# A change to a kernel

A Trainium2 kernel in raw Bass. Each change is traced through the code before it is run; then its result is given, and at the end why.

## The inputs

From the reference program:

~~~python
D_MODEL = 1024
BATCH = 1
SEQ = 512
DEPTH = 2
GRID_W = 64
CTX_LEN = 256
HEAD_DIM = 64
ATTN_HEADS = 8
KV_HEADS = 2
Q_PER_KV = ATTN_HEADS // KV_HEADS
ATTN_WIDTH = ATTN_HEADS * HEAD_DIM
KV_WIDTH = KV_HEADS * HEAD_DIM
WINDOW = 128
BLOCK = 128
FOURIER_GROUPS = 4
FOURIER_GROUP_DIM = 64
FOURIER_WIDTH = FOURIER_GROUPS * FOURIER_GROUP_DIM
CONV_GROUPS = 4
CONV_WIDTH = 256
CONV_TAPS = 3
MIX_WIDTH = ATTN_WIDTH + FOURIER_WIDTH + CONV_WIDTH
PROJ_SIZES = (ATTN_WIDTH, KV_WIDTH, KV_WIDTH, ATTN_WIDTH,
              FOURIER_WIDTH, FOURIER_WIDTH,
              CONV_WIDTH, CONV_WIDTH, CONV_WIDTH, CONV_WIDTH)
PROJ_WIDTH = 2 * ATTN_WIDTH + 2 * KV_WIDTH + 2 * FOURIER_WIDTH + 4 * CONV_WIDTH
ROPE_FREQS = HEAD_DIM // 4
ROPE_BASE = 10000.0
NORM_EPS = 1e-6
A_HEADS = 6
A_PAIRS = ((128, 1), (512, 4), (2048, 16))
B_HEADS = 4
B_QK_DIM = 32
B_V_DIM = 2 * B_QK_DIM
C_HEADS = 6
C_Q_LORA = 256
C_KV_LORA = 128
C_NOPE = 64
C_ROPE = 32
C_V = 64
ROPE_THETA = 10000.0
def setup_inputs(seed=0):
    out = dict(first_inputs(seed))
    for name, value in second_inputs(seed + 1).items():
        if name != "x":
            out[name + "_2"] = value
    return out
def setup_inputs(seed=0):
    import zlib
    import numpy as np
    out = dict(_drawn_inputs(seed))
    spreads = {}
    factors = {'b_mod': 2.918,
     'sink': 8.0,
     'conv_b': 8.0,
     'q_norm_g_2': 8.0,
     'kv_norm_g_2': 8.0,
     'diff_lambda_2': 7.142,
     'subln_g_2': 6.466}
    for name, (base, spread) in spreads.items():
        noise = np.random.default_rng([zlib.crc32(name.encode()), seed]).standard_normal(out[name].shape)
        drawn = base * np.exp(spread * noise) if base else spread * noise
        out[name] = __import__('jax').numpy.asarray(drawn.astype(out[name].dtype))
    for name, factor in factors.items():
        out[name] = (out[name] * factor).astype(out[name].dtype)
    return out
~~~

## The kernel

This version passes the check below. Parts that the changes do not touch are left out, as marked.

~~~python
from contextlib import ExitStack
import numpy as np
import concourse.bass as bass
from concourse import mybir
F32 = mybir.dt.float32
F32R = mybir.dt.float32r
ALU = mybir.AluOpType
ACT = mybir.ActivationFunctionType
AX_X = mybir.AxisListType.X
P = 128
D = 1024
KD = D // P
SEQ, CTX, DEPTH = 512, 256, 2
XT, CT = SEQ // P, CTX // P
TOK = SEQ + CTX
NT = XT + CT
HD = 64
# ... lines 18 to 21 left out
A_HEADS, B_HEADS, C_HEADS = 6, 4, 6
# ... lines 23 to 27 left out
UP_SLOT = 1
TILE = 2048
PIECE = 512
HALF = 1024
ROPE = 32
QC = HD + ROPE
class Signal:
    def __init__(self, nc, ctx, seen, name):
        self.sem = ctx.enter_context(nc.semaphore(name))
        self.seen = seen.setdefault(name, {})
        self.count = 0
    def nth(self, key, by=1):
        self.count += by
        self.seen[key] = self.count
        return by
    def name_latest(self, key):
        self.seen[key] = self.count
    def at(self, key):
        return self.seen.get(key, 1)
    def after(self, key):
        return self.sem, self.at(key)
def _constants():
# ... lines 50 to 65 left out
    c["rot"] = rotation(P, 16)
# ... lines 67 to 93 left out
    pick = np.zeros((2, A_HEADS + B_HEADS), f)
# ... lines 95 to 103 left out
def _program(nc, I, out, seen):
    ctx = ExitStack()
    with ctx:
        base = -(-nc.sbuf_base // 64) * 64
        names = {}
        def at(name, shape, off, dt=F32):
            n = 4 * int(np.prod(shape[1:]))
            assert base + off + n <= nc.sbuf_usable_end, (name, off, n)
            names[name] = (off, n)
            return nc.alloc_sbuf_tensor_at(name, shape, dt, offset=base + off)
        off = 0
        def put(name, shape, dt=F32):
# ... lines 116 to 124 left out
        rot = put("rot", [P, P])
# ... lines 126 to 139 left out
        table = put("table", [BUCKETS + 2, A_HEADS + B_HEADS])
# ... lines 141 to 199 left out
        qr = at("qr", [P, 2, SEQ], names["g_hi"][0] + 4 * C_HEADS * SEQ)
# ... lines 201 to 212 left out
        bq = put("bq", [P, 2 * B_HEADS, SEQ], F32R)
        bk = put("bk", [P, 2 * B_HEADS, SEQ], F32R)
        vb = put("vb", [P, XT, 256])
        strips = put("strips", [P, B_HEADS + A_HEADS - 1, SEQ])
        c_in = at("c_in", [P, XT, 416], names["strips"][0] + 4 * B_HEADS * SEQ)
# ... lines 218 to 223 left out
        vc = at("vc", [P, XT, 384], names["w_lo"][0] + 4 * TILE * UP_SLOT)
        sc2 = [at(f"sc2_{i}", [P, SEQ], names["w_hi"][0] + 4 * (TILE * UP_SLOT + SEQ * i)) for i in range(4)]
        sc2.append(at("sc2_4", [P, SEQ], names["w_lo"][0] + 4 * (TILE * UP_SLOT + XT * 384)))
# ... lines 227 to 238 left out
        rr = at("rr", [A_HEADS + B_HEADS, SEQ + P], uf_at)
        hot = at("hot", [BUCKETS + 2, SEQ + P], uf_at + 4 * (SEQ + P))
        junk = at("junk", [P, D], uf_at)
        ps = ctx.enter_context(nc.psum_tensor("ps", [P, 8, 512], F32))
        ps_flat = ps[:].rearrange("p b n -> p (b n)")
        row = nc.dram_tensor("bias_row", [A_HEADS + B_HEADS, SEQ + P], F32).ap()
        scratch = nc.dram_tensor("bias_rows", [A_HEADS + B_HEADS, P * (SEQ + P)], F32).ap()
# ... lines 246 to 280 left out
        s_mm = Signal(nc, ctx, seen, "mm")
# ... lines 282 to 291 left out
        s_proj = Signal(nc, ctx, seen, "proj")
# ... lines 293 to 300 left out
        s_roped = Signal(nc, ctx, seen, "roped")
        s_rot = Signal(nc, ctx, seen, "rot")
# ... lines 303 to 314 left out
        s_strips = Signal(nc, ctx, seen, "strips")
# ... lines 316 to 374 left out
        def second_tiles(l):
            y = DEPTH + l
            t = []
            for what, *cut in SECOND:
                if what == "up":
                    up = []
                    for k in range(2):
                        w = I["w_uq_2"][l][P * k:P * k + P, :].rearrange("p (h c) -> p h c", h=C_HEADS)
                        for at_col, a, e in ((0, HD, QC), (C_HEADS * ROPE, 0, HD)):
                            o, n = C_HEADS * QC * k + at_col, C_HEADS * (e - a)
                            up.append((lambda r, o=o, n=n: r[:, o:o + n].rearrange("p (h c) -> p h c", h=C_HEADS), w[:, :, a:e]))
                    w = I["w_ukv_2"][l].rearrange("p (h c) -> p h c", h=C_HEADS)
                    for g in range(2):
                        o, n = 2 * C_HEADS * QC + C_HEADS * HD * g, C_HEADS * HD
# ... lines 389 to 441 left out
        def width(what):
            if what[1] == "up":
                return 2 * C_HEADS * (QC + HD)
# ... lines 445 to 455 left out
        consts = [(rot[:], I["rot"]),
# ... lines 457 to 490 left out
                                  out=ao1[:, i, HD * h:HD * h + HD], sink=sinks[:, l * HEADS + h:l * HEADS + h + 1]))
            return u
        def strip(head):
            if head < A_HEADS - 1:
                return strips[:, B_HEADS + head, :]
            if head == A_HEADS - 1:
                return strips_g[:, 1, :]
            return strips[:, head - A_HEADS, :]
        SLOT_ORDER = (3, 0, 2, 1)
        EARLY = 8
        EARLY_AT = (0, 1, 2, 3, 4, 0, 2, 4)
        EARLY_AMONG = ((0, 1), (2,), (3,), (4,), (5,), (6,), (7,), ())
        assert len(EARLY_AT) == EARLY
        def units2():
            def unit(kind, h, i, q, k, v, mask, at_col):
                n = P * (i + 1)
                return dict(kind=kind, head=h, i=i, n=n, q=q[:, P * i:P * i + P], k=k[:, 0:n], vs=[v[:, j, HD * h:HD * h + HD] for j in range(i + 1)],
                            mask=mask[:, 384 - P * i:SEQ], col=at_col + HD * h, second=False, first=False)
            pairs, others = [], []
            for h in range(B_HEADS):
                for i in SLOT_ORDER:
                    two = [unit("b", h, i, bq[:, 2 * h + m, :], bk[:, 2 * h + m, :], vb, strip(A_HEADS + h), 384) for m in range(2)]
                    two[0]["first"], two[1]["second"] = True, True
                    pairs.append(two)
            for h in range(C_HEADS):
                others += [unit("c", h, i, qc[0:QC, h, :], kc[0:QC, h, :], vc, strips_g[:, 0, :], 640) for i in SLOT_ORDER]
            for h in range(A_HEADS):
                others += [unit("a", h, i, qa[:, h, :], ka[:, h // 2, :], va, strip(h), 0) for i in (SLOT_ORDER if h < A_HEADS - 1 else (3, 2, 1, 0))]
            u = [x for two in pairs[:EARLY // 2] for x in two]
            done = 0
            for n, two in enumerate(pairs[EARLY // 2:]):
                upto = (n + 1) * 34 // len(pairs[EARLY // 2:])
                u += two + others[done:upto]
                done = upto
            u += others[done:]
            ranks, seen_heads = [], set()
            for i, x in enumerate(u):
                x["rank"] = None
                if not x["first"]:
                    x["rank"] = len(ranks)
                    ranks.append(i)
                    x["opens"] = (x["kind"], x["head"]) not in seen_heads
                    seen_heads.add((x["kind"], x["head"]))
# ... lines 534 to 546 stand in the diff
            return UNITS[i]["rank"] if 0 <= i < len(UNITS) else None
        turn_step = {turns(step): step for step in range(STEPS)}
        last_of = {}
        for r, i in enumerate(RANKS):
            last_of[UNITS[i]["kind"], UNITS[i]["head"]] = r
        out_step = {what: turn_step[r + 3] if r + 3 <= LAST else STEPS for what, r in last_of.items()}
        B_DONE = max(out_step["b", h] for h in range(B_HEADS))
        chunk_heads = {k: [("a", 2 * k), ("a", 2 * k + 1)] if k < 3 else [("b", 2 * (k - 3)), ("b", 2 * (k - 3) + 1)] if k < 5
                       else [("c", 2 * (k - 5)), ("c", 2 * (k - 5) + 1)] for k in range(KD)}
        turn_at = {}
        for k in (5, 6, 7, 0, 1, 2):
            e = max(out_step[w] for w in chunk_heads[k])
            if e + 4 < STEPS:
                turn_at[e + 2] = k
        REST = [k for k in (0, 1, 3, 4, 2) if k not in turn_at.values()]
        AB = (4, 6, 1, 3, 4, 6)
        BB = {"bq": (1, 3), "bk": (5, 7)}
        CB = {"kn": (6, 1, 3), "qn": (0, 4, 6)}
        VCB = (2, 1, 3, 5)
        ROTB = (5, 7)
        TURNED = {}
        for step in range(STEPS):
            if turns(step) is not None:
                TURNED["unit", turns(step)] = T_BANKS[len(TURNED) % N_T]
            if step in turn_at:
                TURNED["chunk", turn_at[step]] = T_BANKS[len(TURNED) % N_T]
        def bank_of(y, what, t):
            if what == "h":
                return 2 * (t % 2)
            return 2 * ((t + 2) % 4) if y == DEPTH else 2 * t
        SIDES = (2, 3, 0, 1)
        EARLY1 = 4
        SIDE_STEPS = (10, 14, 18, 22)
        def score_at(i):
            return 0 if i < EARLY1 else 1024 * (i % 2)
        def slots(y):
            return sc, pt, 1024, (2, 1, 2, 4)
        block = ctx.enter_context(nc.Block())
        @block.sync
        def _(sp):
            for n, (what, loads, _) in enumerate(stream):
                if n >= RAW:
                    if stream[n - RAW][0] in FIRST:
# ... lines 590 to 604 left out
                if what == (0, "bc"):
                    sp.wait_ge(s_bias_row.sem, 16)
                    for h in range(A_HEADS + B_HEADS):
# ... lines 608 to 632 left out
        def _(pool):
# ... lines 634 to 655 left out
            for i, what in enumerate(splits):
# ... lines 657 to 661 left out
                if what[1:] == ("o", 0, 0):
                    R = slice(HD, QC)
                    pool.wait_ge(s_kr_parts.sem, s_kr_parts.at(what[0]))
                    pool.wait_ge(s_tile_lo.sem, s_tile_lo.at(splits[i - 1]))
                    pool.tensor_tensor(kc[R, 0, :], qr[R, 1, :], tmp_c[R, 1, :], ALU.add).then_inc(s_kr_all.sem, s_kr_all.nth((what[0], 0)))
# ... lines 667 to 674 left out
        def _(act):
# ... lines 676 to 805 left out
            for l in range(DEPTH):
# ... lines 807 to 810 left out
                def fm(what, c, func, dst, scale=1.0, which=range(parts)):
                    nonlocal n_fm
                    for part in which:
# ... lines 814 to 819 left out
                        act.activation(dst[:, a:a + n], ps[:, b, 0:n], func, scale=scale).then_inc(s_proj.sem, s_proj.nth((l, what, c, part)))
# ... lines 821 to 857 left out
                act.wait_ge(s_roped.sem, s_roped.at((l, 4)))
# ... lines 859 to 877 left out
                act.wait_ge(s_proj.sem, s_proj.at((l, ("ga", 1), 1, parts - 1)))
# ... lines 879 to 996 left out
            for l in range(DEPTH):
# ... lines 998 to 1000 left out
                for t in range(XT):
# ... lines 1002 to 1007 left out
                    act.activation(c_in[:, t, 384:416], ps[:, b, 384:416], ACT.Copy).then_inc(s_proj.sem, s_proj.nth((y, "kr", t)))
# ... lines 1009 to 1022 left out
                for g in range(2):
                    act.wait_ge(s_mm.sem, s_mm.at((y, "bv", 0, g)))
                    act.activation(vb[:, 2 * g:2 * g + 2, :].rearrange("p t c -> p (t c)"), ps[:, 2 * g, :], ACT.Copy).then_inc(s_proj.sem, s_proj.nth((y, "bv", 0, g)))
# ... lines 1026 to 1033 left out
                act.wait_ge(s_bias_rows.sem, 16 * (A_HEADS + B_HEADS))
                def load_strip(h, done):
                    act.dma_start(strip(h), scratch[h, P - 1:P - 1 + P * (SEQ + P - 1)].rearrange(
                        "(p n) -> p n", n=SEQ + P - 1)[:, 0:SEQ]).then_inc(done.sem, done.nth(y, 16))
                for h in range(B_HEADS):
                    load_strip(A_HEADS + h, s_strips_b)
                def a_out(i):
                    act.wait_ge(s_mm.sem, s_mm.at((y, "a", i)))
                    if i < 3:
                        act.activation(qa[0:HD, 2 * i, :], ps[0:HD, AB[i], :], ACT.Copy, scale=-HD ** -0.5).then_inc(s_proj.sem, s_proj.nth((y, "a half", i)))
                        act.activation(qa[HD:P, 2 * i + 1, :], ps[HD:P, AB[i], :], ACT.Copy, scale=-HD ** -0.5).then_inc(s_proj.sem, s_proj.nth((y, "a", i)))
                    else:
                        act.activation(ka[:, i - 3, :], ps[:, AB[i], :], ACT.Copy).then_inc(s_proj.sem, s_proj.nth((y, "a", i)))
                for j in range(3):
                    if j == 2:
                        for i in range(3):
                            act.wait_ge(s_lat.sem, s_lat.at((y, i)))
                            act.activation(cq_hi[:, i, :] if i < 2 else ckv_hi[:], tmp_c[:, i % 2, :], ACT.Copy).then_inc(s_hi.sem, s_hi.nth((y, "c", i)))
                    a_out(2 * j)
                    a_out(2 * j + 1)
                    split_next()
                def exp2(i):
                    u = UNITS[i]
                    p_ = probs_of(i)[:, 0:u["n"]]
                    total = small[:, 1, i % 8:i % 8 + 1] if u["second"] else sums[:, u["sum"]:u["sum"] + 1]
                    act.wait_ge(s_scored.sem, s_scored.at((y, i)))
                    act.activation(p_, p_, ACT.Exp, bias=small[:, 0, i % 8:i % 8 + 1], scale=-1.0,
                                   accum_out=total).then_inc(s_probs.sem, s_probs.nth((y, i)))
                act.wait_ge(s_lam_sums.sem, s_lam_sums.at(y))
                act.activation(lam[:, 2:4], lam[:, 0:2], ACT.Exp).then_inc(s_lam_exp.sem, s_lam_exp.nth(y))
                for i in range(EARLY - 4):
                    exp2(i)
                split_next()
                for t in range(XT):
                    exp2(EARLY - 4 + t)
                    act.wait_ge(s_mm.sem, s_mm.at((y, "av", 1, t)))
                    act.activation(va[:, t, :], ps[:, 2 * t + 1, 0:384], ACT.Copy).then_inc(s_proj.sem, s_proj.nth((y, "av", 1, t)))
                act.activation(qr[HD:QC, 1, :], ps[HD:QC, 2, :], ACT.Copy).then_inc(s_proj.sem, s_proj.nth((y, "kr")))
                act.dma_start(strips_g[:, 0, :], I["causal"]).then_inc(s_causal.sem, s_causal.nth(y, 16))
                for g, n in ((0, P), (1, HD)):
                    act.wait_ge(s_mm.sem, s_mm.at((y, "qr", g)))
                    act.activation(qr[0:n, g, :], ps[0:n, 4 * g, :], ACT.Copy, scale=-QC ** -0.5).then_inc(s_proj.sem, s_proj.nth((y, "qr", g)))
                for what, dst, scale in (("kn", kc, 1.0), ("qn", qc, -QC ** -0.5)):
                    for c in range(3):
# ... lines 1078 to 1086 stand in the diff
                        n = UNITS[RANKS[r]]["n"]
                        act.wait_ge(s_turned.sem, s_turned.at((y, r)))
# ... lines 1089 to 1095 stand in the diff
                    if step == 24:
                        split_next((0,))
                    if step == 26:
                        split_next((1,))
                    if step == B_DONE + 4:
                        root((y, "sub"), 0, 16)
                    if step - 1 in turn_at:
                        k = turn_at[step - 1]
                        act.wait_ge(s_aot.sem, s_aot.at((y, k)))
                        act.activation(g_hi[:, CHUNKS.index(k), :], ps[:, TURNED["chunk", k], :], ACT.Copy).then_inc(s_hi.sem, s_hi.nth((y, "m", k)))
                act.wait_ge(s_mixed.sem, s_mixed.at((y, LAST)))
                for i, w in enumerate(("ln1_g_2", "ln1_b_2")):
                    act.dma_start(ln1[:, i, :], I[w][l].partition_broadcast(P)).then_inc(s_ln.sem, s_ln.nth((y, 1), 16))
                for n, k in enumerate(REST):
                    act.wait_ge(s_aot.sem, s_aot.at((y, k)))
                    act.activation(g_hi[:, CHUNKS.index(k), :], ps[:, n % 4, :], ACT.Copy).then_inc(s_hi.sem, s_hi.nth((y, "m", k)))
                    if n == 1:
                        split_next()
                split_next()
                split_next()
                for t in range(2):
                    root((y, 1, t), t, 1)
                split_next()
                for t in range(2):
                    hi_rows(s_ht, y, "h", t)
                root((y, 1, 2), 2, 1)
                split_next()
                root((y, 1, 3), 3, 1)
                for t in (2, 3):
                    hi_rows(s_ht, y, "h", t)
                for j in range(FC):
                    act.wait_ge(s_mm.sem, s_mm.at((y, "gate", j)))
                    act.activation(tmp_f[:, j % 2, :], ps[:, 2 * ((j + 2) % 4), :], ACT.Silu).then_inc(s_silu.sem, s_silu.nth((y, j)))
                    act.wait_ge(s_glu.sem, s_glu.at((y, j)))
                    act.activation(hid_hi[:, j, :], tmp_f[:, 2 + j % 2, :], ACT.Copy).then_inc(s_hi.sem, s_hi.nth((y, "f", j)))
                    split_next()
                act.wait_ge(s_lo.sem, s_lo.at((y, "f", FC - 1)))
                act.wait_ge(s_hi.sem, s_hi.at((y, "f", FC - 1)))
                for i, w in enumerate(("ln2_g_2", "ln2_b_2")):
                    act.dma_start(ln2[:, i, :], I[w][l].partition_broadcast(P)).then_inc(s_ln.sem, s_ln.nth((y, 2), 16))
                for j in range(FC // 2 - 2):
                    split_next()
# ... lines 1138 to 1149 left out
        def _(pe):
# ... lines 1151 to 1166 left out
            def both_parts(pair, f):
                return f(pair[0]), f(pair[1])
# ... lines 1169 to 1290 left out
            def q0_rows(l, k):
# ... lines 1292 to 1294 left out
                for part, n, a in ((0, SEQ, 0), (1, CTX, SEQ))[0:2 - l]:
# ... lines 1296 to 1299 left out
                    for c in range(2):
                        b = 4 + 2 * part + c if l == 0 else 6 + c
                        if k == 0:
                            pe.wait_ge(*emptied[b])
                            emptied[b] = s_proj.after((l, ("q", 0), c, part))
# ... lines 1305 to 1345 left out
            for l in range(DEPTH):
# ... lines 1347 to 1384 left out
                fm(("q", 1), 0, w, s_proj)
# ... lines 1386 to 1388 left out
                fm(("q", 1), 1, w, s_proj)
                left((l, "q", 1))
                if l == 0:
# ... lines 1392 to 1395 left out
                    pe.matmul(ps[0:A_HEADS + B_HEADS, 6, :], table[:], hot[:, 0:SEQ], start=True, stop=True)
                    pe.matmul(ps[0:A_HEADS + B_HEADS, 7, 0:P], table[:], hot[:, SEQ:SEQ + P], start=True, stop=True).then_inc(s_rr_mm.sem, s_rr_mm.nth(0))
                w = begin((l, "kv"))
                if l == 0:
                    fm(("kv",), 0, w, s_proj, (0, 1))
                    fm(("kv",), 1, w, s_proj, (0, 1))
                else:
                    for part in range(2):
                        n_fm = 4
                        fm(("kv",), 0, w, s_proj, (part,))
                        fm(("kv",), 1, w, s_proj, (part,))
# ... lines 1407 to 1423 left out
                for part, t0, n in ((0, 0, XT), (1, XT, CT)):
                    pe.wait_ge(s_proj.sem, s_proj.at((l, ("kv",), 1, part)))
# ... lines 1426 to 1431 left out
                for what in ("gf", "zc", "bc", "cc", "gc"):
                    w = begin((l, what))
                    for c in range(2):
                        if n_rot < 5:
                            i, b = n_rot, 6 + n_rot % 2
                            pe.wait_ge(*emptied[b])
                            emptied[b] = s_roped.after((l, i))
                            pe.wait_ge(s_proj.sem, s_proj.at((l, ("q", i // 2), i % 2, 0) if i < 4 else (l, ("kv",), 0, 0)))
                            src = q1[:, i, 0:SEQ] if i < 4 else k1[:, 0:SEQ]
                            pe.matmul(ps[:, b, :], rot[:], src, start=True, stop=True).then_inc(s_rot.sem, s_rot.nth((l, i)))
# ... lines 1442 to 1445 left out
                        fm((what,), c, w, s_conv_t if what == "cc" else s_proj)
                    left((l, what))
                for j in range(2):
                    w = begin((l, "ga", j))
                    for c in range(2):
# ... lines 1451 to 1453 left out
                        fm(("ga", j), c, w, s_proj)
# ... lines 1455 to 1549 left out
            for l in range(DEPTH):
# ... lines 1551 to 1587 left out
                for g in range(2):
                    pe.wait_ge(*emptied[2 * g])
                    emptied[2 * g] = s_proj.after((y, "bv", 0, g))
# ... lines 1591 to 1597 left out
                for j in range(3):
                    w = begin((y, "a", j))
                    for c in range(2):
                        i = 2 * j + c
                        fm(AB[i], (y, "a", j), w, c, s_proj.after((y, "a", i)), (y, "a", i))
                    left((y, "a", j))
                    if j == 1:
                        for i, b in enumerate((5, 7, 0, 2)):
                            pe.wait_ge(*emptied[b])
                            emptied[b] = s_lo.after((y, "c", i)) if i < 3 else s_proj.after((y, "kr"))
                            for t in range(XT):
# ... lines 1609 to 1611 left out
                                    m = pe.transpose(ps[:, b, P * t:P * t + P], c_in[:, t, P * i:P * i + P], ident[:])
                                else:
                                    m = pe.transpose(ps[0:QC, b, P * t:P * t + P], c_in[:, t, 416 - QC:416], ident[:])
                            m.then_inc(s_lat_t.sem, s_lat_t.nth((y, i)))
                def score(i):
                    u, b = UNITS[i], S_BANKS[i % N_S]
                    pe.wait_ge(*emptied[b])
                    emptied[b] = s_scored.after((y, i))
                    if u["kind"] == "c":
                        pe.wait_ge(s_roped.sem, s_roped.at((y, 1)))
                        pe.wait_ge(s_kr_all.sem, s_kr_all.at((y, u["head"])))
                        pe.wait_ge(s_proj.sem, s_proj.at((y, "qn", 2, 1)))
                    if u["kind"] == "a":
                        pe.wait_ge(s_padded.sem, s_padded.at(y))
                    pe.matmul(ps[:, b, 0:u["n"]], u["q"], u["k"], start=True, stop=True).then_inc(s_scores.sem, s_scores.nth((y, i)))
                pe.wait_ge(s_b_lo.sem, s_b_lo.at((y, "bk", 1)))
                for kh in range(2):
                    w = both_parts(begin((y, "av", kh)), lambda r: r[:, 0:4 * 384].rearrange("p (k c) -> p k c", k=4))
                    for t in range(XT):
                        if kh == 0:
                            pe.wait_ge(*emptied[2 * t + 1])
                            emptied[2 * t + 1] = s_proj.after((y, "av", 1, t))
                        for k in range(4):
                            need((y, "av", kh), 384 * (k + 1))
                            m = mm3(ps[:, 2 * t + 1, 0:384], both_parts(G, lambda r: r[:, 4 * kh + k, P * t:P * t + P]),
                                    both_parts(w, lambda r: r[:, k, :]), kh == 0 and k == 0, kh == 1 and k == 3)
                        m.then_inc(s_mm.sem, s_mm.nth((y, "av", kh, t)))
                        for i in EARLY_AMONG[XT * kh + t]:
                            score(i)
                    left((y, "av", kh))
                w = begin((y, "up"))
                uq = both_parts(w, lambda r: r[:, 0:2 * C_HEADS * QC].rearrange("p (k c) -> p k c", k=2))
                ukv = both_parts(w, lambda r: r[:, 2 * C_HEADS * QC:2 * C_HEADS * QC + 2 * C_HEADS * HD])
                CQ, CKV = (cq_hi, cq_lo), (ckv_hi, ckv_lo)
                pe.wait_ge(s_lo.sem, s_lo.at((y, "c", 2)))
                def up_q(b, a, n, key):
                    pe.wait_ge(*emptied[b])
                    emptied[b] = s_proj.after((y, *key))
                    for k in range(2):
                        need((y, "up"), C_HEADS * QC * (k + 1))
                        m = mm3(ps[0:n, b, :], both_parts(uq, lambda r: r[:, k, a:a + n]),
                                both_parts(CQ, lambda r: r[:, k, :]), k == 0, k == 1)
# ... lines 1654 to 1659 stand in the diff
                    emptied[b] = s_proj.after((y, "kn", c, 1))
# ... lines 1661 to 1673 stand in the diff
                    emptied[b] = s_proj.after((y, "vc", t))
                    need((y, "up"), 2 * C_HEADS * (QC + HD))
                    mm3(ps[:, b, 0:C_HEADS * HD], both_parts(CKV, lambda r: r[:, P * t:P * t + P]),
                        both_parts(ukv, lambda r: r[:, C_HEADS * HD:2 * C_HEADS * HD]), True, True).then_inc(s_mm.sem, s_mm.nth((y, "vc", t)))
                left((y, "up"))
                def turn_chunk(k, b):
                    pe.wait_ge(*emptied[b])
                    emptied[b] = s_lo.after((y, "m", k))
                    if 3 <= k < 5:
                        pe.wait_ge(s_sub.sem, s_sub.at(y))
                    else:
                        pe.wait_ge(s_o_out.sem, s_o_out.at((y, max(last_of[w] for w in chunk_heads[k]))))
                    for t in range(XT):
                        m = pe.transpose(ps[:, b, P * t:P * t + P], ao[:, t, P * k:P * k + P], ident[:])
                    m.then_inc(s_aot.sem, s_aot.nth((y, k)))
                def mix(r):
                    u, b = UNITS[RANKS[r]], TURNED["unit", r]
                    pe.wait_ge(s_pt.sem, s_pt.at((y, r)))
                    if u["kind"] == "c":
                        pe.wait_ge(s_proj.sem, s_proj.at((y, "vc", XT - 1)))
# ... lines 1694 to 1700 stand in the diff
                        score(step)
                    r = turns(step)
                    if r is not None:
                        i, b = RANKS[r], TURNED["unit", r]
                        if UNITS[i]["second"]:
                            pe.wait_ge(s_paired.sem, s_paired.at((y, i)))
                        else:
                            pe.wait_ge(s_probs.sem, s_probs.at((y, i)))
                        pe.wait_ge(*emptied[b])
                        emptied[b] = s_o_out.after((y, r))
                        for j in range(len(UNITS[i]["vs"])):
                            m = pe.transpose(ps[:, b, P * j:P * j + P], probs_of(i)[:, P * j:P * j + P], ident[:])
                        m.then_inc(s_turned.sem, s_turned.nth((y, r)))
                        if r >= 2:
                            mix(r - 2)
                    if step in turn_at:
                        turn_chunk(turn_at[step], TURNED["chunk", turn_at[step]])
                mix(LAST - 1)
                mix(LAST)
                for n, k in enumerate(REST[:-1]):
                    turn_chunk(k, n % 4)
                for kh in (0, 1):
                    w = both_parts(begin((y, "o", 0, kh)), lambda r: r.rearrange("p (k c) -> p k c", k=4))
                    for t in range(XT):
                        if kh == 0:
                            pe.wait_ge(*emptied[4 + t])
                            emptied[4 + t] = s_resid.after((y, 1, 0, t))
                        for k in range(4):
                            need((y, "o", 0, kh), 512 * (k + 1))
                            if t == 0:
                                pe.wait_ge(s_lo.sem, s_lo.at((y, "m", CHUNKS[4 * kh + k])))
                            m = mm3(ps[:, 4 + t, :], both_parts(G, lambda r: r[:, 4 * kh + k, P * t:P * t + P]),
                                    both_parts(w, lambda r: r[:, k, :]), kh == 0 and k == 0, kh == 1 and k == 3)
                        m.then_inc(s_mm.sem, s_mm.nth((y, "o", 0, t) if kh else (y, "o part", 0, t)))
                        if kh == 0 and t == 0:
                            turn_chunk(REST[-1], (len(REST) - 1) % 4)
                    left((y, "o", 0, kh))
                ws = []
                for t, kh in paired():
                    if len(ws) == kh:
                        ws.append(both_parts(begin((y, "o", 1, kh)), lambda r: r.rearrange("p (k c) -> p k c", k=4)))
                    if kh == 0:
# ... lines 1743 to 1753 left out
                def half_rows(j, half, turned=None):
# ... lines 1755 to 1761 left out
                    for c, key in enumerate(("gate", "ffup")):
# ... lines 1763 to 1767 left out
                        if c == 0 and turned is not None:
# ... lines 1769 to 1812 left out
        def _(dve):
# ... lines 1814 to 1823 left out
            def attend(y, units, second):
# ... lines 1825 to 1834 left out
                def divide(st):
                    i = st - 2
# ... lines 1837 to 1839 left out
                def rows_out(st):
                    i = st - late
# ... lines 1842 to 1850 left out
                for st in range(2, len(units) + late):
                    if EARLY1 <= st < len(units):
                        dve.wait_ge(s_turned.sem, s_turned.at((y, st - n_b)))
                        scored(st)
                    if n_o > 1:
                        rows_out(st)
                    divide(st)
                    if n_o == 1:
                        rows_out(st)
                    second(st)
# ... lines 1861 to 1884 left out
            def summed_in(n):
# ... lines 1886 to 1888 left out
                if n < 6:
                    dve.wait_ge(s_proj.sem, s_proj.at((at_l, tuple(key), c, 1)))
# ... lines 1891 to 1916 left out
                                ALU.add).then_inc(s_mod_in.sem, s_mod_in.nth((0, "row", i)))
# ... lines 1918 to 1920 left out
                    dve.wait_ge(s_mod_in.sem, s_mod_in.at((0, "row", i)))
# ... lines 1922 to 1974 left out
            for l in range(DEPTH):
# ... lines 1976 to 1978 left out
                if l == 0:
# ... lines 1980 to 1983 left out
                    V.tensor_scalar(rr[:], ps_flat[0:A_HEADS + B_HEADS, 6 * 512:6 * 512 + SEQ + P], -1.0, None, ALU.mult).then_inc(s_rr.sem, s_rr.nth(0))
# ... lines 1985 to 2003 left out
                for i in range(5):
                    x_ = q1[:, i, 0:SEQ] if i < 4 else k1[:, 0:SEQ]
                    dve.wait_ge(s_rot.sem, s_rot.at((l, i)))
                    step(V.tensor_tensor(tmp_p[:, i % 2, 0:SEQ], ps[:, 6 + i % 2, :], sin1[:], ALU.mult))
                    step(V.tensor_tensor(x_, x_, cos1[:], ALU.mult))
                    V.tensor_tensor(x_, x_, tmp_p[:, i % 2, 0:SEQ], ALU.add).then_inc(s_roped.sem, s_roped.nth((l, i)))
# ... lines 2010 to 2027 left out
                for c in range(2):
                    for part in range(parts):
                        b, n, a = (n_fm % 4, SEQ, 0) if part == 0 else (4 + n_fm % 2, CTX, SEQ)
                        dve.wait_ge(s_mm.sem, s_mm.at((l, ("cc",), c, part)))
                        dve.wait_ge(s_proj.sem, s_proj.at((l, ("zc",), c, part)))
# ... lines 2033 to 2036 left out
                for c in range(2):
                    if l == 0:
                        weigh(10 + c)
                    dve.wait_ge(s_proj.sem, s_proj.at((l, ("gc",), c, parts - 1)))
# ... lines 2041 to 2078 left out
                def side_lo(st):
                    if st > 0 and st % n_q == 0 and st // n_q + 1 < HEADS:
                        q_lo(st // n_q + 1)
                    if st in (2, 3):
                        mixed_gate(st - 2, 0)
                    if st == 3 and both:
                        mixed_gate(0, 1)
                        mixed_gate(1, 1)
                    if st - 2 in SIDE_STEPS:
                        c = SIDES[SIDE_STEPS.index(st - 2)]
# ... lines 2089 to 2161 left out
            for l in range(DEPTH):
# ... lines 2163 to 2198 left out
                def scored(i):
                    u = UNITS[i]
                    n = u["n"]
                    dve.wait_ge(s_scores.sem, s_scores.at((y, i)))
                    V.tensor_tensor_reduce(probs_of(i)[:, 0:n], ps[:, S_BANKS[i % N_S], 0:n], u["mask"], 1.0, 3.0e38, ALU.add, ALU.min,
                                           small[:, 0, i % 8:i % 8 + 1]).then_inc(s_scored.sem, s_scored.nth((y, i)))
                def pair(i):
                    u = UNITS[i]
                    n, ratio = u["n"], small[:, 2, i % 8:i % 8 + 1]
                    dve.wait_ge(s_probs.sem, s_probs.at((y, i)))
                    step(V.reciprocal(ratio, small[:, 1, i % 8:i % 8 + 1]))
                    step(V.tensor_scalar(ratio, ratio, sums[:, u["sum"]:u["sum"] + 1], lam[:, 4:5], ALU.mult, ALU.mult))
                    V.scalar_tensor_tensor(probs_of(i)[:, 0:n], probs_of(i)[:, 0:n], ratio, probs_of(i - 1)[:, 0:n],
                                           ALU.mult, ALU.add).then_inc(s_paired.sem, s_paired.nth((y, i)))
# ... lines 2213 to 2215 left out
                dve.wait_ge(s_lam_exp.sem, s_lam_exp.at(y))
                step(V.scalar_tensor_tensor(lam[:, 4:5], lam[:, 3:4], lam[:, 2:3], lam_c[:, 0:1], ALU.subtract, ALU.add))
                for i in range(4, EARLY):
                    if i > 4:
                        dve.wait_ge(s_paired.sem, s_paired.at((y, (1, 3, 5)[i - 5])))
                    scored(i)
                    pair(2 * (i - 4) + 1)
                R = slice(HD, QC)
                for g, n in ((0, P), (1, QC)):
                    dve.wait_ge(s_rot.sem, s_rot.at((y, g)))
                    step(V.tensor_tensor(tmp_c[0:n, g, :], ps[0:n, ROTB[g], :], sin2[0:n, :], ALU.mult))
                    V.tensor_tensor(qr[0:n, g, :], qr[0:n, g, :], cos2[0:n, :], ALU.mult).then_inc(s_kr_parts.sem, s_kr_parts.nth(y))
                    dve.wait_ge(s_kr_parts.sem, s_kr_parts.count)
                    for h in range(4 * g, 4 if g == 0 else C_HEADS):
                        own = slice(32 * (h % 4), 32 * (h % 4) + 32)
                        V.tensor_tensor(qc[R, h, :], qr[own, g, :], tmp_c[own, g, :], ALU.add).then_inc(s_roped.sem, s_roped.nth((y, g)))
                def sub_norm(st):
                    o = ao[:, :, 384:640].rearrange("p t (h d) -> p t h d", d=HD)
                    sq = sq_b[:].rearrange("p (t h) d -> p t h d", t=XT)
                    if st == B_DONE + 1:
                        dve.wait_ge(s_o_out.sem, s_o_out.at((y, max(last_of["b", h] for h in range(B_HEADS)))))
                        step(V.tensor_tensor(sq, o, o, ALU.mult))
                    if st == B_DONE + 2:
                        step(V.tensor_reduce(ssq[:, 0:16], sq_b[:], AX_X, ALU.add))
                        V.tensor_scalar(ssq[:, 0:16], ssq[:, 0:16], 1.0 / HD, 1e-5, ALU.mult, ALU.add).then_inc(s_var.sem, s_var.nth((y, "sub")))
                    if st == B_DONE + 6:
                        inverse((y, "sub"), 0, 16)
                        step(V.tensor_scalar(rstd[:, 0:16], rstd[:, 0:16], lam_c[:, 1:2], None, ALU.mult))
                        r = rstd[:, 0:16].rearrange("p (t h) -> p t h", t=XT).unsqueeze(3).broadcast_to((P, XT, B_HEADS, HD))
                        step(V.tensor_tensor(o, o, r, ALU.mult))
                    if st == B_DONE + 7:
                        g = subln[:].unsqueeze(1).unsqueeze(1).broadcast_to((P, XT, B_HEADS, HD))
                        V.tensor_tensor(o, o, g, ALU.mult).then_inc(s_sub.sem, s_sub.nth(y))
                def rows_out2(r):
                    u = UNITS[RANKS[r]]
                    if u["kind"] == "b":
                        step(V.reciprocal(recips[:, u["sum"]:u["sum"] + 1], sums[:, u["sum"]:u["sum"] + 1]))
                    elif u["opens"]:
                        a = u["sum"] - u["i"]
                        dve.wait_ge(s_probs.sem, s_probs.at((y, RANKS[last_of[u["kind"], u["head"]]])))
                        step(V.reciprocal(recips[:, a:a + XT], sums[:, a:a + XT]))
                    dve.wait_ge(s_mixed.sem, s_mixed.at((y, r)))
# ... lines 2258 to 2263 stand in the diff
                            dve.wait_ge(s_paired.sem, s_paired.at((y, st - N_B + 1)))
                        elif st >= EARLY + N_B:
                            dve.wait_ge(s_turned.sem, s_turned.at((y, UNITS[st - N_B]["rank"])))
                        if u["kind"] == "c":
                            dve.wait_ge(s_causal.sem, s_causal.at(y))
# ... lines 2269 to 2278 stand in the diff
                        dve.wait_ge(s_kr_all.sem, s_kr_all.at((y, C_HEADS - 1)))
                        lo_part(g_lo[:, CHUNKS.index(k), :], ps[:, TURNED["chunk", k], :], g_hi[:, CHUNKS.index(k), :], (y, "m", k), (y, "m", k))
                assert B_DONE + 7 < STEPS
                for r in range(LAST - 2, LAST + 1):
                    rows_out2(r)
                for n, k in enumerate(REST):
                    lo_part(g_lo[:, CHUNKS.index(k), :], ps[:, n % 4, :], g_hi[:, CHUNKS.index(k), :], (y, "m", k), (y, "m", k))
                def residual(n, ch, t, key, bank, counted=True):
                    dve.wait_ge(s_mm.sem, s_mm.at(key))
                    x_ = res[:, t, 512 * ch:512 * ch + 512]
                    V.scalar_tensor_tensor(x_, x_, ALPHA, ps[:, bank, :], ALU.mult, ALU.add).then_inc(s_resid.sem, s_resid.nth((y, n, ch, t)))
                    if counted:
                        dve.wait_ge(s_resid.sem, s_resid.at((y, n, ch, t)))
                        step(V.bn_stats(bn[:, t, ch, :], x_))
                def statistics(n, t):
                    step(V.bn_aggr(mean_var[:, t, :], bn[:, t, :, :].rearrange("p c s -> p (c s)")))
                    V.tensor_scalar(ssq[:, t:t + 1], mean_var[:, t, 1:2], LN_EPS, None, ALU.add).then_inc(s_var.sem, s_var.nth((y, n, t)))
                def norm(n, w, done, t):
                    dve.wait_ge(s_ln.sem, s_ln.at((y, n)))
                    if (n, l) == (2, DEPTH - 1) and t < XT - 1:
                        dve.wait_ge(s_root.sem, s_root.at((y, n, t)))
                        step(V.scalar_tensor_tensor(res[:, t, :], res[:, t, :], centre[:, t, 1:2], w[:, 0, :], ALU.add, ALU.mult))
                    else:
                        step(V.scalar_tensor_tensor(res[:, t, :], res[:, t, :], mean_var[:, t, 0:1], w[:, 0, :], ALU.subtract, ALU.mult))
                    inverse((y, n, t), t, 1)
                    if (n, l, t) == (2, DEPTH - 1, XT - 1):
                        for half in range(2):
                            c = slice(512 * half, 512 * half + 512)
                            V.scalar_tensor_tensor(res[:, t, c], res[:, t, c], rstd[:, t:t + 1], w[:, 1, c], ALU.mult,
                                                   ALU.add).then_inc(done.sem, done.nth((y, t, half)))
                    else:
                        V.scalar_tensor_tensor(res[:, t, :], res[:, t, :], rstd[:, t:t + 1], w[:, 1, :], ALU.mult,
                                               ALU.add).then_inc(done.sem, done.nth((y, t)))
                for t in range(XT):
                    residual(1, 0, t, (y, "o", 0, t), 4 + t)
                for t in range(XT):
                    residual(1, 1, t, (y, "o", 1, t), 4 + t)
                    statistics(1, t)
                    if t == 2:
                        lo_rows(y, "h", 1)
                    norm(1, ln1, s_normed, t)
                    if t == 1:
# ... lines 2321 to 2366 left out
~~~

## The check

Each version is built for the chip and then run in the instruction-level simulator with its race detector on. The run must end, and the outputs must be finite and agree with the reference within bounds. A version can fail by a data race, a semaphore race, a deadlock, NaN or inf, wrong values, a read of memory that it has not written, or a refusal by the build. The simulator fills memory that was never written with NaN and refuses most reads of bytes that still belong to an earlier tile.

## Change 1, to the kernel above

~~~diff
--- before.py
+++ after.py
@@ -534,13 +534,13 @@
                 x["sum"] = 4 * (dict(a=0, b=A_HEADS, c=A_HEADS + B_HEADS)[x["kind"]] + x["head"]) + x["i"]
             return u, ranks
         N_S, N_T, N_B, N_P = 3, 5, 5, 3
-        S_BANKS, T_BANKS = (0, 4, 6), (2, 1, 3, 5, 7)
+        S_BANKS, T_BANKS = (4, 6, 0), (2, 1, 3, 5, 7)
         UNITS, RANKS = units2()
         STEPS = len(UNITS) + N_B - 1
         FROM = N_B
         LOADS_FROM = EARLY + N_B + 1
         def probs_of(i):
-            return strips[:, B_HEADS + EARLY_AT[i], :] if i < EARLY else sc2[i % N_B]
+            return strips[:, B_HEADS + EARLY_AT[i], :] if i < EARLY else sc2[(i - EARLY) % N_B]
         LAST = len(RANKS) - 1
         def turns(step):
             i = step - (N_B - 1)
@@ -1078,9 +1078,13 @@
                         act.wait_ge(s_mm.sem, s_mm.at((y, what, c)))
                         for g in range(2):
                             act.activation(dst[0:HD, 2 * c + g, :], ps[HD * g:HD * g + HD, CB[what][c], :], ACT.Copy, scale=scale).then_inc(s_proj.sem, s_proj.nth((y, what, c, g)))
-                act.wait_ge(s_mm.sem, s_mm.at((y, "vc", XT - 1)))
-                for t in range(XT):
+                def vc_out(t):
+                    act.wait_ge(s_mm.sem, s_mm.at((y, "vc", t)))
                     act.activation(vc[:, t, :], ps[:, VCB[t], 0:384], ACT.Copy).then_inc(s_proj.sem, s_proj.nth((y, "vc", t)))
+                exp2(EARLY)
+                exp2(EARLY + 1)
+                for t in range(XT - 1):
+                    vc_out(t)
                 for step in range(FROM, STEPS):
                     r = turns(step)
                     if r is not None:
@@ -1089,7 +1093,9 @@
                         if r >= N_P:
                             act.wait_ge(s_mixed.sem, s_mixed.at((y, r - N_P)))
                         act.activation(pt2[r % N_P][:, 0:n], ps[:, TURNED["unit", r], 0:n], ACT.Copy).then_inc(s_pt.sem, s_pt.nth((y, r)))
-                    if EARLY <= step < len(UNITS):
+                    if step == FROM:
+                        vc_out(XT - 1)
+                    if EARLY + 2 <= step < len(UNITS):
                         exp2(step)
                     if LOADS_FROM <= step < LOADS_FROM + A_HEADS:
                         load_strip(step - LOADS_FROM, s_strips)
@@ -1654,6 +1660,11 @@
                     return m
                 for g, n in ((0, P), (1, HD)):
                     up_q(4 * g, P * g, n, ("qr", g)).then_inc(s_mm.sem, s_mm.nth((y, "qr", g)))
+                def turn_rope(g, n):
+                    pe.wait_ge(*emptied[ROTB[g]])
+                    emptied[ROTB[g]] = s_roped.after((y, g))
+                    pe.wait_ge(s_proj.sem, s_proj.at((y, "qr", g)))
+                    pe.matmul(ps[0:n, ROTB[g], :], rot[0:n, 0:n], qr[0:n, g, :], start=True, stop=True).then_inc(s_rot.sem, s_rot.nth((y, g)))
                 for c in range(3):
                     b = CB["kn"][c]
                     pe.wait_ge(*emptied[b])
@@ -1661,13 +1672,12 @@
                     need((y, "up"), 2 * C_HEADS * QC + C_HEADS * HD)
                     mm3(ps[:, b, :], both_parts(ukv, lambda r: r[:, P * c:P * c + P]), both_parts(CKV, lambda r: r[:]),
                         True, True).then_inc(s_mm.sem, s_mm.nth((y, "kn", c)))
-                for g, n in ((0, P), (1, QC)):
-                    pe.wait_ge(*emptied[ROTB[g]])
-                    emptied[ROTB[g]] = s_roped.after((y, g))
-                    pe.wait_ge(s_proj.sem, s_proj.at((y, "qr", g)))
-                    pe.matmul(ps[0:n, ROTB[g], :], rot[0:n, 0:n], qr[0:n, g, :], start=True, stop=True).then_inc(s_rot.sem, s_rot.nth((y, g)))
+                    if c > 0:
+                        turn_rope(*((0, P), (1, QC))[c - 1])
                 for c in range(3):
                     up_q(CB["qn"][c], C_HEADS * ROPE + P * c, P, ("qn", c, 1)).then_inc(s_mm.sem, s_mm.nth((y, "qn", c)))
+                for i in range(EARLY, EARLY + 2):
+                    score(i)
                 for t in range(XT):
                     b = VCB[t]
                     pe.wait_ge(*emptied[b])
@@ -1694,7 +1704,7 @@
                     for j, v in enumerate(u["vs"]):
                         m = pe.matmul(ps[:, b, 0:HD], pt2[r % N_P][:, P * j:P * j + P], v, start=j == 0, stop=j == len(u["vs"]) - 1)
                     m.then_inc(s_mixed.sem, s_mixed.nth((y, r)))
-                for i in range(EARLY, EARLY + N_S):
+                for i in range(EARLY + 2, EARLY + N_S):
                     score(i)
                 for step in range(FROM, STEPS):
                     if EARLY + N_S <= step < len(UNITS):
@@ -2258,6 +2268,10 @@
                     V.tensor_scalar(ao[:, u["i"], u["col"]:u["col"] + HD], ps[:, TURNED["unit", r], 0:HD], recips[:, u["sum"]:u["sum"] + 1], None,
                                     ALU.mult).then_inc(s_o_out.sem, s_o_out.nth((y, r)))
                 for st in range(EARLY, STEPS):
+                    if turns(st) is not None and turns(st) >= 3:
+                        rows_out2(turns(st) - 3)
+                    if EARLY <= st - 2 < len(UNITS) and UNITS[st - 2]["second"]:
+                        pair(st - 2)
                     if st < len(UNITS):
                         u = UNITS[st]
                         if st >= EARLY + N_B and UNITS[st - N_B]["first"]:
@@ -2269,10 +2283,6 @@
                         if u["kind"] == "a":
                             dve.wait_ge(s_strips.sem, s_strips.at(y))
                         scored(st)
-                    if EARLY <= st - 2 < len(UNITS) and UNITS[st - 2]["second"]:
-                        pair(st - 2)
-                    if turns(st) is not None and turns(st) >= 3:
-                        rows_out2(turns(st) - 3)
                     sub_norm(st)
                     if st - 2 in turn_at:
                         k = turn_at[st - 2]
~~~

### Trace

1. The diff, hunk by hunk.
- `S_BANKS` becomes (4, 6, 0). `probs_of(i)` for i >= 8 becomes `sc2[(i - EARLY) % N_B]`.
- ACT: `vc_out(t)` waits for its own t. `exp2(8)` and `exp2(9)` move before the loop, ahead of `vc_out(0..2)`, and `vc_out(3)` goes to step 5 after the `pt2` copy. The loop's exps start at 10.
- PE: the two rope matmuls (banks 5, 7) move into the `kn` loop after c = 1 and c = 2. `score(8)` and `score(9)` move before the `vc` matmuls, leaving `score(10)` after them.
- DVE: inside each `st`, `rows_out2` and then `pair` run before `scored`.

2. Unit numbers. `pairs[:4]` gives units 0..7. With `upto = (n + 1) * 34 // 12`, the groups of others end at 2, 5, 8, 11, 14, 17, 19, 22 and so on. Units 8, 9 are a b pair, 10, 11 are c, 12, 13 b, 14..16 c. There are 80 units and STEPS = 84. Ranks: unit 1→0, 3→1, 5→2, 7→3, 9→4, 10→5.

3. Early score banks. Units 0..7 use 4, 6, 0, 4, 6, 0, 4, 6. Unit 0 waits `emptied[4]`, left by `(y,"a",4)`. Unit 2 waits `emptied[0]`, left by `s_lo` of `(y,"c",2)`. Does unit 0 lose a needed ordering, since its scores land in `strips[:, 4]`, the bytes of `c_in`? PE's transposes of `c_in` precede `score(0)` on PE. The Trainium skill's TensorE page says matmuls start and complete in program order, and DVE's write waits on `s_scores`. Those reads are therefore over.

4. Banks in the up phase. `qr` uses bank 0 (emptied by scored 5) and bank 4 (scored 6). `kn` uses 6 (scored 7), 1 and 3 (av 1,0 and 1,1). Rope uses 5 and 7 (av 1,2 and 1,3). `qn` uses 0, 4, 6 after `qr` 0, `qr` 1 and `kn` 0. All go through `pe.wait_ge(*emptied[b])`.
`score(8)`: 8 % 3 = 2, bank 0, waits `qn` 0. `score(9)`: bank 4, waits `qn` 1. `score(10)`: 10 % 3 = 1, bank 6, waits `qn` 2. With the old tuple unit 8 would have had bank 6, so the rotation matches the `qn` order. `vc` uses 2, 1, 3, 5, emptied by "kr", `kn` 1, `kn` 2 and `s_roped` (y,0). No bank is entered unread.

5. Moved rope. `turn_rope(0, P)` waits `s_proj` of `("qr", 0)`, and `turn_rope(1, QC)` waits `("qr", 1)`. Rows HD:QC of `qr[:,1]` come from the ACT "kr" copy, which increments the same semaphore earlier on ACT. ACT reaches both `qr` copies before any `kn` wait, so PE waiting between `kn` 1 and `kn` 2 closes no cycle. `b` inside the loop is not altered by the helper. The rope matmuls that DVE's rope writes wait for already preceded `qn` and `vc` in the old order; the newly overlapped reader is `kn` c = 2, on `ckv` and the up tile, and `vc` still reads both kinds of operand later.

6. Byte aliasing, the likely danger. `vc` and `sc2_4` lie in `w_lo` at TILE * UP_SLOT; `sc2_0..3` lie at the same slot of `w_hi`. Suppose that slot holds the `up` tile, as its name says. Columns: `uq` 0:1152, `kn` part 1152:1536, `vc` part 1536:1920.
- `sc2_0` is 0:512 and `sc2_1` is 512:1024, both inside `uq`. Units 8 and 9 write them after `s_scores` 8 and 9, and those scores follow all `qn` matmuls on PE.
- The hi columns still needed by `vc` matmuls are 1536:1920, in `sc2_3`, unit 11. Unit 11 is scored after `vc`. `sc2_2` (1024:1536) belongs to unit 10, also after `vc`.
- With the old i % 5, unit 8 would have written `sc2_3` and raced; the remapping is what prevents it.
- `vc[:, t]` covers lo columns 384t..384t+384, up to 1536 at t = 3. `vc` matmuls read lo 1536:1920, so writing `vc` 0 while `vc` 1..3 run touches only finished `uq` and `kn` columns. `sc2_4` (lo 1536:2048) is first written by unit 12.

Could the splitting still read `w_hi` 0:1024 when unit 8 writes? `need((y,"up"), 1536)` has been passed by PE before `score(8)`, covering those columns. Safe.

7. Reuse of `sc2`. For st = 13, (13−8) % 5 = 0, the buffer of unit 8. Unit 8 is `first`, so DVE waits `s_paired` 9, issued at st 11. For st = 15 the buffer of unit 10 is guarded by `s_turned` of rank 5. The five fresh units 8..12 need no guard. The reuse distance is five under either mapping.

8. ACT order. `exp2(8)` needs DVE st 8, where `turns(8)` is None (unit 4 is first) and `pair(6)` is excluded. `exp2(9)` needs st 9: `turns(9)` = 2 < 3. Neither DVE step waits on the ACT loop. `vc_out(0..2)` follow.
PE `score(10)` waits rope, `s_kr_all` and `qn` 2. PE step 5 then needs `emptied[2]` = `vc` 0, done. ACT step 5 waits `s_turned` 0, copies, then does `vc_out(3)`. Bank 5 is next wanted by rank 3 at PE step 11. Ranks 1 and 2 use banks 1 and 3 at steps 7 and 9. `mix` of a c unit waits `vc` 3. No cycle.

9. DVE reorder. `rows_out2(r-3)` at st waits `s_mixed` r−3, which PE issues when rank r−1 turns, at a step no later than st−1. That needs scores up to st−1 (thus `scored` up to st−4) and `pair` of units up to st−5, run at st−3 or earlier. First trip: st 11, rank 3, `rows_out2(0)`; `mix(0)` is at PE step 9. `pair(9)` follows, needing `exp2(9)`, which ACT has already run.

10. `rows_out2` of the opening rank of an a or c head also waits `s_probs` of the head's last unit L. Formerly `scored(st)` came first, so L = st was allowed; now L must be at most st−1. Head C0: x = 10, L = 15, rank 8 is unit 14, st = 18. The widest spread is others 16..19 (head C4), shaped x | bb | x+3, x+4 | bb | x+7. Ranks: x+2, x+3, x+4 are r0+1..r0+3, so st = x+8 and L = x+7. It is scored at st x+7, and ACT's exp at step x+7 waits on the turn of x+3 and on `mix(r0-1)`, both earlier. One step to spare. Splits 1|3 and 2|2 give L = x+5, and after 34 others they are consecutive.

11. Last trips: st = 83 turns LAST and runs `rows_out2(LAST-3)`; the tail runs LAST−2..LAST. `sub_norm` stays after `rows_out2`. The column `small[:, 0, 0]` rewritten by unit 16 was read by `exp2(8)`, finished because `s_turned` of unit 11 is waited for.

12. Strip loads. `load_strip(0)` at step 14 overwrites `strips[:, 4]`, last read for unit 5 by PE step 9. ACT has waited later `s_turned` values by then. Which slot each later tile takes is left out.

13. Weighing. No fault is found. The riskiest new access is DVE writing `sc2_0` and `sc2_1` over the up tile while `vc` matmuls run. It is closed by `sc2[(i - EARLY) % N_B]`, which keeps units 8 and 9 in finished `uq` columns, and by the wait on `s_scores`. The next is the deadlock margin in `rows_out2`, which holds by one step. The forecast is a pass.

Verdict before the run: it passes the check (chance of passing: 88 in 100).

### Result

The version passed the check. It also gave the right result on a Trainium2 chip.

## Why change 1 passed

A near version failed with a data race:

~~~text
RaceCondition: Single-core race (core 0)
WRITE(sc2_3_146) without proper synchronization with prior op READ(w_hi_50) which is PE instruction #4231, but this WRITE is only synchronized with PE instructions through #4221.
Prior Instruction I-9496 :  PE Matmult out=[dt.float32@ps_set+1536:[[4096, 128], [1, 384]]] in=[dt.float32r@w_hi_50_set+3584:[[4096, 128], [1, 384]], dt.float32r@ckv_hi_126_set+256:[[512, 128], [1, 128]]] start_tensor_calc=False stop_tensor_calc=True tile_size=(128, 128) tile_position=(0, 0)  update:S[mm]++1
[cut]
~~~

From that version to this one:

~~~diff
--- before.py
+++ after.py
@@ -541,5 +541,5 @@
         LOADS_FROM = EARLY + N_B + 1
         def probs_of(i):
-            return strips[:, B_HEADS + EARLY_AT[i], :] if i < EARLY else sc2[i % N_B]
+            return strips[:, B_HEADS + EARLY_AT[i], :] if i < EARLY else sc2[(i - EARLY) % N_B]
         LAST = len(RANKS) - 1
         def turns(step):
~~~

The most fragile place is the upper slot of `w_hi`. While the `up` tile lies there, `sc2_0` to `sc2_3` share its bytes. The change issues `score(8)` and `score(9)` before the `vc` matmuls, so DVE may write `probs_of(8)` while PE still reads the weights. In tile columns, `uq` is 0:1152, the `kn` part 1152:1536 and the `vc` part 1536:1920.

`sc2[(i - EARLY) % N_B]` gives units 8 and 9 `sc2_0` and `sc2_1`, columns 0:1024. Every `up_q` matmul reading them precedes those scores on PE, and DVE waits on `s_scores`. Units 10 and 11 take the next two buffers, and their scores follow all the `vc` matmuls.

The near version used `sc2[i % N_B]`, so unit 8 got `sc2_3`. The message names that write against a read of `w_hi` at element 3584 = 2048 + 1536. The output at `ps` element 1536 is bank 3, and the `ckv_hi` offset of 256 is t = 2, so the read belongs to the `vc` product for t = 2, which `mm3` issues after `score(8)`. DVE was ordered only through PE #4221, before #4231. Before the change every score from 8 on followed `vc`, which protected the old mapping.

The rule, from the code and the message: a score's semaphore covers only the PE reads issued up to that score.

The trace in hindsight. The forecast was right. Step 6 decided it: it laid the columns of the tile over the `sc2` buffers and named in advance the race of unit 8 on `sc2_3`, which the near version's message confirms. Step 6 only supposed that the upper slot holds the `up` tile, since the slot choice is not printed; the read of `w_hi` at element 3584 settles it for the hi half. Step 10 does not list the 3|1 split (heads C2 and A1). There L is x+5 and the wait falls at x+8, so its conclusion stands. Step 12 left the slots of later tiles open, and the pass finds no race there. The pass also bears out the absence of a deadlock in steps 8 to 10.

To carry over. When scores are issued ahead of matmuls that still read a weight tile, lay the score buffers over that tile column by column, and check that each early unit's buffer covers only columns whose last read precedes that unit's own score.
